# A change to a kernel

A Trainium2 kernel in raw Bass. Each change is traced through the code before it is run; then its result is given, and at the end why.

## The inputs

From the reference program:

~~~python
D_MODEL = 1024
BATCH = 1
SEQ = 256
DEPTH = 2
N_EVEN = (DEPTH + 1) // 2
N_ODD = DEPTH // 2
HEAD_DIM = 64
N_HEADS = D_MODEL // HEAD_DIM
N_KV_HEADS = 4
GROUP = N_HEADS // N_KV_HEADS
Q_WIDTH = N_HEADS * HEAD_DIM
KV_WIDTH = N_KV_HEADS * HEAD_DIM
QKV_WIDTH = Q_WIDTH + 2 * KV_WIDTH
WINDOW = 128
BLOCK = 128
NEG_INF = -1e30
POOL_WINDOWS = (2, 4, 8, 16)
N_POOL_GROUPS = len(POOL_WINDOWS)
POOL_GROUP_DIM = D_MODEL // N_POOL_GROUPS
D_FF = 2816
N_EXPERTS = 8
TOP_K = 2
D_FF_EXPERT = 3584
RMS_EPS = 1e-5
kernel_name = "hybrid_swa_sink_alibi_pool_moe_trunk"
_drawn_inputs = setup_inputs
def setup_inputs(seed: int = 0) -> dict:
    key = jax.random.key(seed)
    ks = jax.random.split(key, 24)
    f32 = jnp.float32
    nrm = lambda k, shape, scale: jax.random.normal(k, shape, f32) * scale
    gain = lambda k, shape: 1.0 + 0.05 * jax.random.normal(k, shape, f32)
    return {
        "x": jax.random.normal(ks[0], (BATCH, SEQ, D_MODEL), f32),
        "attn_norm": gain(ks[1], (N_EVEN, D_MODEL)),
        "attn_w_qkv": nrm(ks[2], (N_EVEN, D_MODEL, QKV_WIDTH), D_MODEL ** -0.5),
        "attn_sinks": nrm(ks[3], (N_EVEN, N_HEADS), 0.5),
        "attn_w_o": nrm(ks[4], (N_EVEN, Q_WIDTH, D_MODEL), Q_WIDTH ** -0.5),
        "ffn_norm": gain(ks[5], (N_EVEN, D_MODEL)),
        "ffn_w_gate": nrm(ks[6], (N_EVEN, D_MODEL, D_FF), D_MODEL ** -0.5),
        "ffn_w_up": nrm(ks[7], (N_EVEN, D_MODEL, D_FF), D_MODEL ** -0.5),
        "ffn_w_down": nrm(ks[8], (N_EVEN, D_FF, D_MODEL), D_FF ** -0.5),
        "pool_norm": gain(ks[9], (N_ODD, D_MODEL)),
        "pool_w": nrm(ks[10], (N_ODD, N_POOL_GROUPS, POOL_GROUP_DIM, POOL_GROUP_DIM), POOL_GROUP_DIM ** -0.5),
        "pool_scale": gain(ks[11], (N_ODD, D_MODEL)),
        "moe_norm": gain(ks[12], (N_ODD, D_MODEL)),
        "moe_w_router": nrm(ks[13], (N_ODD, D_MODEL, N_EXPERTS), D_MODEL ** -0.5),
        "moe_w_gate": nrm(ks[14], (N_ODD, N_EXPERTS, D_MODEL, D_FF_EXPERT), D_MODEL ** -0.5),
        "moe_w_up": nrm(ks[15], (N_ODD, N_EXPERTS, D_MODEL, D_FF_EXPERT), D_MODEL ** -0.5),
        "moe_w_down": nrm(ks[16], (N_ODD, N_EXPERTS, D_FF_EXPERT, D_MODEL), D_FF_EXPERT ** -0.5),
        "final_norm": gain(ks[17], (D_MODEL,)),
    }
def setup_inputs(seed=0):
    import zlib
    import numpy as np
    out = dict(_drawn_inputs(seed))
    spreads = {}
    factors = {}
    for name, (base, spread) in spreads.items():
        noise = np.random.default_rng([zlib.crc32(name.encode()), seed]).standard_normal(out[name].shape)
        drawn = base * np.exp(spread * noise) if base else spread * noise
        out[name] = __import__('jax').numpy.asarray(drawn.astype(out[name].dtype))
    for name, factor in factors.items():
        out[name] = (out[name] * factor).astype(out[name].dtype)
    return out
~~~

## The kernel

This version passes the check below. Parts that the changes do not touch are left out, as marked.

~~~python
from contextlib import ExitStack
import concourse.bass as bass
from concourse import mybir
F32 = mybir.dt.float32
I32 = mybir.dt.int32
U32 = mybir.dt.uint32
ALU = mybir.AluOpType
ACT = mybir.ActivationFunctionType
AX_X = mybir.AxisListType.X
P = 128
BANK = 512
D, S, T = 1024, 256, 2
KD = D // P
# ... lines 14 to 16 left out
NE, FE = 8, 3584
# ... lines 18 to 23 left out
FFN_TILES = (6, 6, 5, 5)
NFT = sum(FFN_TILES)
FH = FE // 2
FJ = FH // 4
NI = FH // P
ID = NI // 2
BASE, EXT = 64, 32
CAP = BASE + EXT
ROUNDS = -(-S // CAP)
NIT = ROUNDS * NE
# ... lines 34 to 38 left out
assert NFT * P == F0 and PER_IT % SLOTS == 0 and ID * D == SLOT and KD * 2 * FJ == SLOT
# ... lines 40 to 46 left out
class Steps:
    def __init__(self, eng, sem):
        self.eng, self.sem, self.n, self.loop = eng, sem, 0, 0
    def step(self, ins):
        ins.then_inc(self.sem, 1)
        self.n += 1
    def wait(self):
        self.eng.wait_ge(self.sem, self.n + self.loop)
    def link(self, ins):
        self.step(ins)
        self.wait()
def trunk_kernel(nc, x, norm_gains, attn_w_qkv, attn_sinks, attn_w_o, ffn_w_gate, ffn_w_up,
                 ffn_w_down, pool_w, pool_scale, moe_w_router, moe_w_gate,
                 moe_w_up, moe_w_down, final_norm, out):
    with ExitStack() as ctx:
        def sb(name, shape, dt=F32):
            return ctx.enter_context(nc.sbuf_tensor(name, shape, dt))
        def sem(name):
            return ctx.enter_context(nc.semaphore(name))
        bank = [ctx.enter_context(nc.psum_tensor(f"bank{i}", [P, BANK], F32)) for i in range(8)]
# ... lines 67 to 76 stand in the diff
        iota_f = sb("iota_f", [P, CAP])
        slot_id = sb("slot_id", [P, 2 * P])
        eps_t = sb("eps_t", [P, 1])
        warm = sb("warm", [P, 1])
        ssq = sb("ssq", [P, T])
        std = sb("std", [P, T])
        rstd = sb("rstd", [P, T])
        def part(t, at, *shape):
            n = 1
            for d in shape:
                n *= d
            v = t[:, at:at + n]
            if len(shape) == 2:
                v = v.rearrange("p (a b) -> p a b", a=shape[0])
            elif len(shape) == 3:
                v = v.rearrange("p (a b c) -> p a b c", a=shape[0], b=shape[1])
            elif len(shape) == 4:
                v = v.rearrange("p (a b c d) -> p a b c d", a=shape[0], b=shape[1], c=shape[2])
            return v
        prob = [part(ring[4], 2048 * u, 2, 4, 2 * P) for u in range(2)]
        pT = part(ring[4], 4096, 2, 2, 4, P)
        kT = part(ring[4], 6144, 2, S)
        vv = part(ring[4], 6656, T, KVW)
        hT = part(ring[5], 0, KD, S)
        qT = part(ring[5], 2048, 8, S)
        oT = part(ring[5], 4096, 8, S)
        dist = part(ring[5], 6144, 2 * P)
        iota_w = part(ring[5], 6400, 2 * P)
        iota_i = part(ring[5], 6656, 2 * P).bitcast(I32)
        aT = part(arena, 0, NFT, S)
        silu0 = part(arena, 5632, 2, S)
        band = part(arena, 6144, 4, S + P)
# ... lines 109 to 127 stand in the diff
        esink = sb("esink", [P, 2, 8])
        rden = sb("rden", [P, 2, 8])
        lg = sb("lg", [P, T, NE])
        top = sb("top", [P, T, 8])
        topi = sb("topi", [P, T, 8], U32)
        gate2 = sb("gate2", [P, T, 4])
        pick = sb("pick", [P, T, 2, NE])
        mask = sb("mask", [P, T, NE])
        comb = sb("comb", [P, T, NIT + 1])
        slot = sb("slot", [P, T, NIT + 1])
        cnt = sb("cnt", [P, NE])
        key = sb("key", [P, NE])
        ranked = sb("ranked", [P, NE])
        order = sb("order", [P, NE], U32)
        OVER, COL = NIT + 2, NIT + 3
        flagf = sb("flagf", [P, COL + NIT + 1])
        flags = sb("flags", [P, COL + NIT + 1], I32)
# ... lines 145 to 148 left out
        final_in = sem("final_in")
        full = [sem(f"full{i}") for i in range(SLOTS)]
        pool_step = sem("pool_step")
# ... lines 152 to 157 stand in the diff
        dist_ready = sem("dist_ready")
        zeros_ready = sem("zeros_ready")
        pw_scaled = sem("pw_scaled")
        egate_ready = sem("egate_ready")
        disp_part = sem("disp_part")
# ... lines 163 to 183 left out
        down0_done = sem("down0_done")
        pooled = sem("pooled")
# ... lines 186 to 196 left out
        disp_ready = sem("disp_ready")
        dispw_ready = sem("dispw_ready")
        gather_done = sem("gather_done")
        xg_ready = sem("xg_ready")
# ... lines 201 to 211 left out
        hidx_ready = sem("hidx_ready")
# ... lines 213 to 220 left out
        y_ready = sem("y_ready")
        yx_ready = sem("yx_ready")
        ctr_done = sem("ctr_done")
        sc_ready = sem("sc_ready")
        scat_done = sem("scat_done")
        xadd_done = sem("xadd_done")
# ... lines 227 to 267 left out
        def _(sp):
# ... lines 269 to 318 left out
            with sp.If(over > 0):
                for r in range(1, ROUNDS):
                    with sp.Fori(0, NE, 1) as i:
                        load_expert(i + r * NE, sp.value_load(flags[0:1, bass.ds(i + COL, 1)],
                                                              min_val=0, max_val=NE - 1))
                sp.wait_ge(gate_done, 4 * NIT)
                sp.wait_ge(gatex_done, 4 * NIT)
            with sp.Else():
# ... lines 327 to 335 left out
        def _(pool):
            own = Steps(pool, pool_step)
            def select(t, pattern, base, mult, op, fill):
                own.link(nc.gpsimd.affine_select(out=t, in_=t, compare_op=op, fill=fill, base=base,
                                                 pattern=pattern, channel_multiplier=mult))
            own.step(nc.gpsimd.memset(eps_t[:, :], EPS))
            own.link(nc.gpsimd.memset(ident[:, :], 0.0))
            nc.gpsimd.affine_select(out=ident[:, :], in_=ident[:, :], compare_op=ALU.not_equal, fill=1.0,
                                    base=0, pattern=[[-1, P]], channel_multiplier=1).then_inc(ident_ready, 1)
            pool.wait_ge(ident_ready, 1)
            own.link(nc.gpsimd.iota(iota_i, pattern=[[-1, 2 * P]], base=P, channel_multiplier=1))
            own.link(nc.gpsimd.tensor_copy(dist[:, :], iota_i))
# ... lines 348 to 356 stand in the diff
            for b in (0, P + BASE):
                own.link(nc.gpsimd.tensor_copy(slot_id[:, b:b + BASE], iota_f[:, 0:BASE]))
            for b in range(BASE, P + BASE, EXT):
                own.link(nc.gpsimd.tensor_copy(slot_id[:, b:b + EXT], iota_f[:, BASE:CAP]))
            own.link(nc.gpsimd.memset(flagf[:, :], 0.0))
            nc.gpsimd.memset(flagf[:, COL + NIT:COL + NIT + 1], float(NIT)).then_inc(const_ready, 1)
            pool.wait_ge(band_counts, 1)
            for g, w in enumerate(WINDOWS):
                b0 = band[:, g, 0:S]
                b1 = band[:, g, S:S + P]
                for b, n in ((b0, S), (b1, P)):
                    select(b, [[1, n]], 0, -1, ALU.is_ge, 0.0)
# ... lines 369 to 381 stand in the diff
            own = Steps(act, act_step)
            def preload(func):
                own.wait()
                own.step(nc.scalar.activation(warm[:, :], eps_t[:, :], func))
            act.wait_ge(ident_ready, 1)
            own.step(nc.scalar.activation(warm[:, :], eps_t[:, :], ACT.Sqrt))
            def norm(q, t):
# ... lines 389 to 392 left out
                own.link(nc.scalar.activation(nrm[:, t, :], xres[:, t, :], ACT.Square,
# ... lines 394 to 406 left out
            def exps(u, n):
                act.wait_ge(negm_ready, u + 1)
                w0 = P if n == 0 else 0
                for h in range(8):
                    pr = prob[u % 2][:, h // 4, h % 4, w0:]
                    own.step(nc.scalar.activation(pr, pr, ACT.Exp, bias=negm[:, u % 2, h:h + 1],
# ... lines 413 to 459 left out
            def flag(at):
                one = flags[0:1, at:at + 1] if isinstance(at, int) else flags[0:1, bass.ds(at, 1)]
                return act.value_load(one, min_val=0, max_val=1)
            def expert(it):
                ext = flag(it + 1)
                for j in range(4):
                    act.wait_ge(gate_done, 4 * it + j + 1)
                    if j >= 2:
                        act.wait_ge(hid_ready, 4 * it + j - 1)
                    nc.scalar.activation(sil[:, j % 2, :], bank[2 * (j % 2)][:, 0:FJ],
# ... lines 470 to 481 stand in the diff
                                             ACT.Copy).then_inc(oddu_ready, 1)
                    with act.Else():
                        act.sem_inc(oddg_ready, 1)
                        act.sem_inc(silx_ready, 1)
                        act.sem_inc(oddu_ready, 1)
                for b in (0, 2):
                    act.wait_ge(htr_done, 4 * it + b + 1)
                    i, n = 4 * b, min(4, NI - 4 * b)
                    nc.scalar.activation(hg[:, i:i + n, :],
                                         bank[HTR_BANK[b]][:, 0:n * P].rearrange("p (i s) -> p i s", i=n),
                                         ACT.Copy).then_inc(hgA_ready, 1)
                with act.If(ext > 0):
                    act.wait_ge(hxtr_done, 2 * it + 1)
                    nc.scalar.activation(hgx[:, 0:7, :],
                                         bank[6][:, 0:7 * 64].rearrange("p (i s) -> p i s", i=7),
                                         ACT.Copy).then_inc(hgxA_ready, 1)
                with act.Else():
                    act.sem_inc(hgxA_ready, 1)
                act.wait_ge(ctr_done, it + 2)
                nc.scalar.activation(sc[:, :, :], bank[4][:, :].rearrange("p (a q) -> p a q", a=4),
                                     ACT.Copy).then_inc(sc_ready, 1)
                act.wait_ge(down_done, 4 * it + 4)
                nc.scalar.activation(y[0:64, 0, :], bank[2][0:64, :], ACT.Copy).then_inc(y_ready, 1)
            for it in range(NE):
                expert(it)
            over = act.value_load(flags[0:1, OVER:OVER + 1], min_val=0, max_val=1)
            with act.If(over > 0):
                with act.Fori(NE, NIT, 1) as it:
                    expert(it)
            with act.Else():
                pass
            preload(ACT.Sqrt)
            for t in range(T):
                norm(4, t)
                act.wait_ge(rstd_ready, t + 1)
                nc.scalar.activation(out_rows(t)[:, BANK:D], out_rows(t)[:, BANK:D], ACT.Copy,
                                     scale=rstd[:, t:t + 1]).then_inc(out_ready, 1)
        @block.vector
        def _(dve):
# ... lines 521 to 526 left out
            def gained(dst, src, gi, n):
                g = gains[:, gi:gi + n].rearrange("p (k o) -> p k o", o=1)
                return nc.vector.tensor_tensor(dst, src, g.broadcast_to([P, n, dst.shape[2]]), ALU.mult)
# ... lines 530 to 536 left out
            def add_x(t, banks, wait, value):
                dve.wait_ge(wait, value)
                for h in range(2):
                    xs = xres[:, t, h * BANK:h * BANK + BANK]
                    ins = nc.vector.tensor_tensor(xs, bank[banks + 2 * t + h][:, :], xs, ALU.add)
                    if h == 0:
                        own.step(ins)
                    else:
                        own.wait()
                        ins.then_inc(x_ready, 1)
# ... lines 547 to 556 left out
            gained(router[:, :, :], router[:, :, :], 3 * KD, KD).then_inc(router_ready, 1)
# ... lines 558 to 562 left out
            own.wait()
            nc.vector.reciprocal(band[:, :, 0:S], band[:, :, 0:S]).then_inc(band_counts, 1)
            dve.wait_ge(dist_ready, 1)
            def scores(u, m, n):
# ... lines 567 to 571 left out
                for h in range(8):
                    slope = 2.0 ** (-8.0 * (8 * m + h + 1) / NH)
                    ins = nc.vector.scalar_tensor_tensor(
# ... lines 575 to 579 left out
                    else:
                        ins.then_inc(s_read, 1)
                own.wait()
# ... lines 583 to 615 left out
            own.wait()
            dve.sem_inc(pw_scaled, 1)
            def keep_poolT(t):
                for kh in range(2):
                    dve.wait_ge(pooled, 2 * t + kh + 1)
# ... lines 621 to 629 left out
            def add_mix(t, h):
                dve.wait_ge(mix_done if h else mixh_done, t + 1)
                xs = xres[:, t, h * BANK:h * BANK + BANK]
# ... lines 633 to 643 left out
            cols8 = iota_f[:, 0:NE].rearrange("p (t e) -> p t e", t=1).broadcast_to([P, T, NE])
            for t in range(T):
                dve.wait_ge(logits_done, t + 1)
                own.link(nc.vector.tensor_copy(lg[:, t, :], bank[4 + t][:, 0:NE]))
                own.link(nc.vector.max(top[:, t, :], lg[:, t, :]))
                own.link(nc.vector.max_index(topi[:, t, :], top[:, t, :], lg[:, t, :]))
                own.link(nc.vector.tensor_tensor(
                    pick[:, t, :, :], cols8,
                    topi[:, t, 0:2].rearrange("p (j o) -> p j o", o=1).broadcast_to([P, T, NE]), ALU.is_equal))
# ... lines 653 to 656 left out
            own.link(nc.vector.scalar_tensor_tensor(
                out=slot[:, :, 0:NE], in0=bank[0][:, 0:T * NE].rearrange("p (t e) -> p t e", t=T),
                scalar=1000.0, in1=mask[:, :, :], op0=ALU.add, op1=ALU.mult))
            own.link(nc.vector.tensor_scalar(slot[:, :, 0:NE], slot[:, :, 0:NE], -1000.0, None, ALU.add))
            def flag(at, top=1):
                one = flags[0:1, at:at + 1] if isinstance(at, int) else flags[0:1, bass.ds(at, 1)]
# ... lines 663 to 686 stand in the diff
            own.link(nc.vector.tensor_copy(cnt[:, :], bank[1][:, 0:NE]))
            own.link(nc.vector.scalar_tensor_tensor(out=key[:, :], in0=iota_f[:, 0:NE], scalar=-1.0 / 16,
                                                    in1=cnt[:, :], op0=ALU.mult, op1=ALU.add))
            own.link(nc.vector.tensor_scalar(key[:, 0:1], key[:, 0:1], 1000.0, None, ALU.add))
            own.link(nc.vector.max(ranked[:, :], key[:, :]))
            own.link(nc.vector.max_index(order[:, :], ranked[:, :], key[:, :]))
            own.link(nc.vector.tensor_scalar(ranked[:, 0:1], ranked[:, 0:1], -1000.0, None, ALU.add))
# ... lines 694 to 697 left out
            for r in range(ROUNDS):
                own.step(nc.vector.tensor_scalar(turns(flagf[:, COL + r * NE:COL + r * NE + NE]), by_rank,
                                                 float(r * NE), None, ALU.add))
                own.step(nc.vector.tensor_scalar(turns(flagf[:, 1 + r * NE:1 + r * NE + NE]), fullest,
                                                 CAP * r + BASE + 0.5, None, ALU.is_gt))
            own.link(nc.vector.reduce_max(flagf[:, OVER:OVER + 1], cnt[:, :], axis=AX_X))
# ... lines 704 to 710 stand in the diff
            own.link(nc.vector.tensor_tensor(gate2[:, :, 3], gate2[:, :, 1], gate2[:, :, 2], ALU.mult))
            for t in range(T):
                own.link(nc.vector.tensor_scalar(comb[:, t, 0:NE], pick[:, t, 0, :], gate2[:, t, 2:3],
                                                 None, ALU.mult))
                own.link(nc.vector.scalar_tensor_tensor(
                    out=comb[:, t, 0:NE], in0=pick[:, t, 1, :], scalar=gate2[:, t, 3:4],
                    in1=comb[:, t, 0:NE], op0=ALU.mult, op1=ALU.add))
            for r in range(1, ROUNDS):
                own.step(nc.vector.tensor_copy(comb[:, :, r * NE:r * NE + NE], comb[:, :, 0:NE]))
                own.step(nc.vector.tensor_scalar(slot[:, :, r * NE:r * NE + NE], slot[:, :, 0:NE],
                                                 float(CAP * r), None, ALU.subtract))
# ... lines 722 to 728 stand in the diff
                dve.wait_ge(xadd_done, 4 * it + 4)
                for t in range(T):
                    nc.vector.tensor_scalar(dispw[:, t, :], slot_id[:, :], slot[:, t, bass.ds(col, 1)],
                                            comb[:, t, bass.ds(col, 1)], ALU.is_equal,
                                            ALU.mult).then_inc(dispw_ready, 1)
                for j in range(4):
                    js = slice(j * FJ, j * FJ + FJ)
                    dve.wait_ge(up_done, 4 * it + j + 1)
                    dve.wait_ge(sil_ready, 4 * it + j + 1)
                    nc.vector.tensor_tensor(hid[:, js], bank[2 * (j % 2) + 1][:, 0:FJ], sil[:, j % 2, :],
# ... lines 739 to 764 stand in the diff
                                          bank[HTR_BANK[b]][:, 0:n * P].rearrange("p (i s) -> p i s", i=n)
                                          ).then_inc(hgV_ready, 1)
                with dve.If(ext > 0):
                    dve.wait_ge(hxtr_done, 2 * it + 2)
                    nc.vector.tensor_copy(hgx[:, 7:14, :],
                                          bank[7][:, 0:7 * 64].rearrange("p (i s) -> p i s", i=7)
                                          ).then_inc(hgxV_ready, 1)
                with dve.Else():
                    dve.sem_inc(hgxV_ready, 1)
                dve.wait_ge(down_done, 4 * it + 4)
                nc.vector.tensor_copy(y[64:128, 1, :], bank[2][64:128, :]).then_inc(y_ready, 1)
                with dve.If(ext > 0):
                    dve.wait_ge(downx_done, 4 * it + 4)
                    for h in range(2):
                        hp = slice(64 - 64 * h, 128 - 64 * h)
                        nc.vector.tensor_copy(y[hp, h, :], bank[3][hp, :]).then_inc(yx_ready, 1)
                with dve.Else():
                    dve.sem_inc(yx_ready, 2)
            def final(n, t):
                if t == 0:
                    dve.wait_ge(xadd_done, 4 * n + 4)
                scattered(n, t, (6, 0)[t])
                dve.wait_ge(xadd_done, 4 * n + 2 * t + 6)
                dve.sem_inc(x_ready, 1)
            for it in range(NE):
# ... lines 790 to 797 stand in the diff
            dve.wait_ge(x_ready, 3 * T + 1)
            dve.wait_ge(final_in, 16)
            own.step(nc.vector.tensor_tensor(out_rows(0), xres[:, 0, :], final_b, ALU.mult))
            with dve.If(over > 0):
                final(NIT, 1)
            with dve.Else():
                final(NE, 1)
            dve.wait_ge(x_ready, 3 * T + 2)
            for t in range(T):
                if t == 1:
                    own.step(nc.vector.tensor_tensor(out_rows(1), xres[:, 1, :], final_b, ALU.mult))
                dve.wait_ge(std_ready, 4 * T + t + 1)
                own.wait()
                nc.vector.reciprocal(rstd[:, t:t + 1], std[:, t:t + 1]).then_inc(rstd_ready, 1)
                dve.wait_ge(rstd_ready, t + 1)
                nc.vector.tensor_scalar(out_rows(t)[:, 0:BANK], out_rows(t)[:, 0:BANK], rstd[:, t:t + 1],
                                        None, ALU.mult).then_inc(out_ready, 1)
        @block.tensor
        def _(pe):
            mm = nc.tensor.matmul
            def chunk_landed(n):
                pe.wait_ge(full[ready_at[n][0]], ready_at[n][1])
            def transposes(q, banks, ts=range(T)):
                for t in ts:
                    pe.wait_ge(nrm_ready, T * q + t + 1)
                    for kh in range(2):
                        for k in range(4):
                            c = (4 * kh + k) * P
                            last = nc.tensor.transpose(bank[banks + 2 * t + kh][:, k * P:k * P + P],
                                                       nrm[:, t, c:c + P], ident[:, :])
# ... lines 828 to 963 left out
            for j, n in enumerate(FFN_TILES):
# ... lines 965 to 971 left out
                for t, f in order:
# ... lines 973 to 975 left out
                    if j == 3 and f == n - 1 and t == 0:
                        last.then_inc(down0_done, 1)
                last.then_inc(down0_done, 1)
                u += n
            def pool_mix(t, src):
                for kh in range(2):
# ... lines 982 to 987 left out
                    if src == t:
                        last.then_inc(pooled, 1)
# ... lines 990 to 1000 left out
            def map_groups(t, half):
                pe.wait_ge(poolT_ready, 2 * t + half + 1)
                for g in (2 * half, 2 * half + 1):
                    for k in range(2):
                        last = mm(bank[4 + 2 * t + half][:, (g % 2) * 2 * P:(g % 2 + 1) * 2 * P],
                                  poolT[:, 2 * g + k, t * P:t * P + P], w[:, 2 * g + k, :],
                                  start=k == 0, stop=k == 1)
                last.then_inc(mix_done if half else mixh_done, 1)
# ... lines 1009 to 1019 left out
            def logits(t):
                for k in range(KD):
                    if k % 4 == 0:
                        pe.wait_ge(rT_ready, 2 * t + k // 4 + 1)
                    last = mm(bank[4 + t][:, 0:NE], rT[:, k, t * P:t * P + P], router[:, k, :],
# ... lines 1025 to 1031 left out
            map_groups(1, 1)
            pe.wait_ge(router_ready, 1)
            pe.wait_ge(const_ready, 1)
            logits(0)
# ... lines 1036 to 1041 stand in the diff
            keep_busy(6)
            pe.wait_ge(mask_ready, 2)
            mm(bank[0][:, NE:2 * NE], upper[:, :], mask[:, 1, :], start=False, stop=True).then_inc(rank_done, 1)
# ... lines 1045 to 1059 stand in the diff
                        mm(bank[banks + h][:, :], sc[:, T * h + t, :], y[:, h, :],
                           start=True, stop=True).then_inc(scat_done, 1)
                with pe.Else():
                    for h in range(2):
# ... lines 1064 to 1070 stand in the diff
                    if j >= 2:
                        pe.wait_ge(hid_ready if up else sil_ready, 4 * it + j - 1)
                    elif j == 1:
# ... lines 1074 to 1083 stand in the diff
                        pe.sem_inc(upx_done if up else gatex_done, 1)
                    with pe.Else():
                        pass
                with pe.If(ext > 0):
                    for up in range(2):
                        w = ring[moe_slot(2 * j + up)][:, :].rearrange("p (k h c) -> p k h c", k=KD, h=2)
                        if j >= 1:
                            pe.wait_ge(upx_ready if up else gatex_ready, 4 * it + j)
                        elif not up:
                            pe.wait_ge(sc_ready, it + 1)
# ... lines 1094 to 1100 stand in the diff
                    pass
# ... lines 1102 to 1121 stand in the diff
                    for i in range(4 * b, min(4 * b + 4, NI)):
# ... lines 1123 to 1129 stand in the diff
                            c = (7 * b + i) * P
                            last = nc.tensor.transpose(bank[6 + b][:, i * 64:i * 64 + 64],
                                                       hidx[0:64, c:c + P], ident[0:64, 0:64])
                        last.then_inc(hxtr_done, 1)
                with pe.Else():
# ... lines 1135 to 1142 left out
                last.then_inc(ctr_done, 1)
                for d in range(4):
# ... lines 1145 to 1147 left out
                    half, i0 = d // 2, (d % 2) * ID
                    for i in range(ID):
                        for h in range(2):
                            last = mm(bank[2][64 * h:64 * h + 64, :],
                                      hg[:, i0 + i, half * BASE:half * BASE + BASE],
                                      w[:, i, h * BANK:h * BANK + BANK],
                                      start=d == 0 and i == 0, stop=d == 3 and i == ID - 1)
                    last.then_inc(down_done, 1)
                    with pe.If(ext < 1):
                        pe.sem_inc(downx_done, 1)
                    with pe.Else():
# ... lines 1159 to 1161 left out
                    with pe.If(ext > 0):
                        pe.wait_ge(hgxA_ready, it + 1)
                        pe.wait_ge(hgxV_ready, it + 1)
                        for ii in range(NI):
                            w = cols(moe_slot(c - 1 + ii // ID), ID, D)
                            for h in range(2):
                                q = 64 - 64 * h + 32 * (ii % 2)
                                last = mm(bank[3][q:q + 32, :], hgx[:, ii, half * EXT:half * EXT + EXT],
                                          w[:, ii % ID, h * BANK:h * BANK + BANK],
                                          start=half == 0 and ii < 2, stop=half == 1 and ii >= NI - 2)
                            if ii % ID == ID - 1:
                                last.then_inc(downx_done, 1)
                    with pe.Else():
                        pass
            def final(n):
                ext = pe.value_load(flags[0:1, n:n + 1], min_val=0, max_val=1)
# ... lines 1178 to 1187 stand in the diff
            for it in range(NE):
                extp, ext = ext, flag(it + 1)
# ... lines 1190 to 1197 stand in the diff
_INS = ["x", "norm_gains", "attn_w_qkv", "attn_sinks", "attn_w_o", "ffn_w_gate", "ffn_w_up",
        "ffn_w_down", "pool_w", "pool_scale", "moe_w_router", "moe_w_gate",
        "moe_w_up", "moe_w_down", "final_norm"]
_NORMS = ("attn_norm", "ffn_norm", "pool_norm", "moe_norm")
def _laid_out(inputs):
# ... lines 1203 to 1205 left out
    laid["attn_w_qkv"] = laid["attn_w_qkv"].reshape(KD, P, 3, BANK).transpose(2, 1, 0, 3)
    laid["attn_w_o"] = laid["attn_w_o"].reshape(2, 2, 4, HD, D).transpose(0, 1, 3, 2, 4).reshape(2, P, 4, D)
    at = [sum(FFN_TILES[:j]) for j in range(4)]
    for name in ("ffn_w_gate", "ffn_w_up"):
        w = laid[name].reshape(KD, P, F0).transpose(1, 0, 2)
        laid[name] = np.concatenate([w[:, :, f * P:(f + n) * P].reshape(-1) for f, n in zip(at, FFN_TILES)])
    w = laid["ffn_w_down"].reshape(NFT, P, D).transpose(1, 0, 2)
    laid["ffn_w_down"] = np.concatenate([w[:, f:f + n].reshape(-1) for f, n in zip(at, FFN_TILES)])
    laid["pool_w"] = laid["pool_w"].reshape(KD, P, 2 * P).transpose(1, 0, 2)
    for name in ("moe_w_gate", "moe_w_up"):
        w = laid[name].reshape(NE, KD, P, 2, 4, FJ).transpose(0, 4, 2, 1, 3, 5)
        laid[name] = w.reshape(NE, 4, P, SLOT)
    laid["moe_w_down"] = laid["moe_w_down"].reshape(NE, 4, ID, P, D).transpose(0, 1, 3, 2, 4).reshape(NE, 4, P, SLOT)
    return laid
def kernel(**inputs):
# ... lines 1221 to 1227 stand in the diff
        a = np.ascontiguousarray(laid[name])
        arrays[name] = a
        args.append(nc.dram_tensor(name, a.shape, mybir.dt.from_np(a.dtype), kind="ExternalInput").ap())
# ... lines 1231 to 1234 left out
~~~

## The check

Each version is built for the chip and then run in the instruction-level simulator with its race detector on. The run must end, and the outputs must be finite and agree with the reference within bounds. A version can fail by a data race, a semaphore race, a deadlock, NaN or inf, wrong values, a read of memory that it has not written, or a refusal by the build. The simulator fills memory that was never written with NaN and refuses most reads of bytes that still belong to an earlier tile.

## Change 1, to the kernel above

~~~diff
--- before.py
+++ after.py
@@ -67,10 +67,8 @@
         ring = [sb(f"ring{i}", [P, SLOT]) for i in range(SLOTS)]
         xres = sb("xres", [P, T, D])
         nrm = sb("nrm", [P, T, D])
-        arena = sb("arena", [P, 7680])
+        arena = sb("arena", [P, 8000])
         ident = sb("ident", [P, P])
-        upper = sb("upper", [P, P])
-        ones = sb("ones", [P, P])
         gains = sb("gains", [P, 4 * KD])
         sinks_b = sb("sinks_b", [P, NH])
         router = sb("router", [P, KD, NE])
@@ -109,19 +107,21 @@
         poolT = part(arena, 0, KD, S)
         rT = part(arena, 2048, KD, S)
         scale_b = part(ring[1], 4096, D)
-        xg = part(arena, 0, KD, CAP)
-        hid = part(arena, 768, FH)
-        hg = part(arena, 768, NI, P)
-        hidx = part(arena, 768 + FH, FH)
-        hgx = part(arena, 768 + FH, NI, BASE)
-        at = 768 + 2 * FH
+        upper = part(arena, 4096, P)
+        ones = part(arena, 4096 + P, P)
+        xg = part(arena, 0, KD, 2 * CAP)
+        hid = part(arena, KD * 2 * CAP, FH)
+        hg = part(arena, KD * 2 * CAP, NI, P)
+        hidx = part(arena, KD * 2 * CAP + FH, FH)
+        hgx = part(arena, KD * 2 * CAP + FH, NI, BASE)
+        at = KD * 2 * CAP + 2 * FH
         sil = part(arena, at, 2, FJ)
-        silx = part(arena, at + 2 * FJ, 2, FJ)
-        y = part(arena, at + 4 * FJ, 2, BANK)
-        sc = part(arena, at + 4 * FJ + 2 * BANK, 4, P)
-        assert at + 4 * FJ + 3 * BANK == 7680
+        silx = part(arena, at + 2 * FJ, FJ)
+        y = part(arena, at + 3 * FJ, 2, BANK)
+        sc = part(arena, at + 3 * FJ + 2 * BANK, 4, P)
+        assert at + 3 * FJ + 3 * BANK == 8000
         final_b = part(ring[4], 0, D)
-        disp = sb("disp", [P, T, CAP])
+        disp = sb("disp", [P, T, 2 * CAP])
         dispw = sb("dispw", [P, T, 2 * P])
         negm = sb("negm", [P, 2, 8])
         rsum = sb("rsum", [P, 2, 8])
@@ -152,6 +152,7 @@
         dve_step = sem("dve_step")
         act_step = sem("act_step")
         const_ready = sem("const_ready")
+        tri_ready = sem("tri_ready")
         band_counts = sem("band_counts")
         band_ready = sem("band_ready")
         ident_ready = sem("ident_ready")
@@ -348,9 +349,6 @@
             select(dist[:, :], [[-1, 2 * P]], P, 1, ALU.is_ge, FAR)
             select(dist[:, :], [[1, 2 * P]], -1, -1, ALU.is_ge, FAR)
             nc.gpsimd.memset(cnt[:, :], 0.0).then_inc(dist_ready, 1)
-            own.step(nc.gpsimd.memset(ones[:, :], 1.0))
-            own.link(nc.gpsimd.memset(upper[:, :], 1.0))
-            select(upper[:, :], [[1, P]], 0, -1, ALU.is_gt, 0.0)
             own.link(nc.gpsimd.iota(iota_i, pattern=[[1, 2 * P]], base=0, channel_multiplier=0))
             own.link(nc.gpsimd.tensor_copy(iota_w, iota_i))
             own.link(nc.gpsimd.tensor_copy(iota_f[:, :], iota_w[:, 0:CAP]))
@@ -369,13 +367,13 @@
                     select(b, [[-1, n]], w - 1, 1, ALU.is_ge, 0.0)
                     own.link(nc.gpsimd.tensor_tensor(b[:, 0:P], b[:, 0:P], ident[:, :], ALU.subtract))
             nc.gpsimd.memset(slot[:, :, NIT:NIT + 1], -1.0).then_inc(band_ready, 1)
-            pool.wait_ge(pooled, 2 * T)
-            own.step(nc.gpsimd.memset(y[:, :, :], 0.0))
-            own.step(nc.gpsimd.memset(comb[:, :, NIT:NIT + 1], 0.0))
-            own.wait()
-            nc.gpsimd.memset(sc[:, :, :], 0.0).then_inc(zeros_ready, 1)
-            pool.wait_ge(zeros_ready, 1)
-            for done, n in ((y_ready, 2), (yx_ready, 2), (sc_ready, 1), (ctr_done, 1), (xadd_done, 4)):
+            pool.wait_ge(down0_done, 5)
+            own.step(nc.gpsimd.memset(ones, 1.0))
+            own.link(nc.gpsimd.memset(upper, 1.0))
+            nc.gpsimd.affine_select(out=upper, in_=upper, compare_op=ALU.is_gt, fill=0.0, base=0,
+                                    pattern=[[1, P]], channel_multiplier=-1).then_inc(tri_ready, 1)
+            nc.gpsimd.memset(comb[:, :, NIT:NIT + 1], 0.0).then_inc(zeros_ready, 1)
+            for done, n in ((y_ready, 2), (yx_ready, 2), (sc_ready, 1), (ctr_done, 1), (scat_done, 4), (xadd_done, 8)):
                 pool.sem_inc(done, n)
         @block.scalar
         def _(act):
@@ -470,12 +468,12 @@
                                          ACT.Silu).then_inc(sil_ready, 1)
                     with act.If(ext > 0):
                         act.wait_ge(gatex_done, 4 * it + j + 1)
-                        if j >= 2:
-                            act.wait_ge(hidx_ready, 4 * it + j - 1)
-                        nc.scalar.activation(silx[0:64, j % 2, :], bank[4][64:128, 0:FJ],
+                        if j >= 1:
+                            act.wait_ge(hidx_ready, 4 * it + j)
+                        nc.scalar.activation(silx[0:64, :], bank[4][64:128, 0:FJ],
                                              ACT.Copy).then_inc(oddg_ready, 1)
                         act.wait_ge(gatex_ready, 4 * it + j + 1)
-                        nc.scalar.activation(silx[0:64, j % 2, :], silx[0:64, j % 2, :],
+                        nc.scalar.activation(silx[0:64, :], silx[0:64, :],
                                              ACT.Silu).then_inc(silx_ready, 1)
                         act.wait_ge(upx_done, 4 * it + j + 1)
                         nc.scalar.activation(hidx[0:64, j * FJ:j * FJ + FJ], bank[5][64:128, 0:FJ],
@@ -663,24 +661,30 @@
                 return dve.value_load(one, min_val=0, max_val=top)
             def column(it):
                 return flag(it + COL, NIT)
-            def dispatch(col):
+            def dispatch(col, side):
                 for t in range(T):
-                    nc.vector.tensor_scalar(disp[:, t, :], iota_f[:, 0:CAP], slot[:, t, bass.ds(col, 1)],
-                                            None, ALU.is_equal).then_inc((disp_part, disp_ready)[t], 1)
-            def keep_xg(n):
+                    nc.vector.tensor_scalar(disp[:, t, side * CAP:side * CAP + CAP], iota_f[:, 0:CAP],
+                                            slot[:, t, bass.ds(col, 1)], None,
+                                            ALU.is_equal).then_inc((disp_part, disp_ready)[t], 1)
+            def keep_xg(e, side):
                 for h in range(2):
-                    dve.wait_ge(gather_done, 2 * n + h - 1)
-                    ins = gained(xg[:, 4 * h:4 * h + 4, :],
-                                 bank[6 + h][:, 0:4 * CAP].rearrange("p (k s) -> p k s", k=4),
-                                 3 * KD + 4 * h, 4)
-                    ins.then_inc(xg_ready, 1)
+                    dve.wait_ge(gather_done, 2 * e + h + 1)
+                    gained(xg[:, 4 * h:4 * h + 4, side * CAP:side * CAP + CAP],
+                           bank[6 + h][:, 0:4 * CAP].rearrange("p (k s) -> p k s", k=4),
+                           3 * KD + 4 * h, 4).then_inc(xg_ready, 1)
+            def keep_pair(e, half):
+                for b in range(2):
+                    k = 4 * half + 2 * b
+                    dve.wait_ge(gather_done, 2 * e + 2 * half + b + 1)
+                    gained(xg[:, k:k + 2, :], bank[6 + b][:, 0:4 * CAP].rearrange("p (k s) -> p k s", k=2),
+                           3 * KD + k, 2).then_inc(xg_ready, 1)
             def scattered(n, t, banks=6):
                 for h in range(2):
                     dve.wait_ge(scat_done, 2 * (n * T + t) + h + 1)
                     hs = slice(h * BANK, h * BANK + BANK)
                     nc.vector.tensor_tensor(xres[:, t, hs], bank[banks + h][:, :], xres[:, t, hs],
                                             ALU.add).then_inc(xadd_done, 1)
-            dispatch(0)
+            dispatch(0, 0)
             own.link(nc.vector.tensor_tensor(gate2[:, :, 0], top[:, :, 1], top[:, :, 0], ALU.subtract))
             nc.vector.tensor_tensor(gate2[:, :, 0], gate2[:, :, 0], rstd[:, :], ALU.mult).then_inc(gap_ready, 1)
             dve.wait_ge(rank_done, 2)
@@ -704,7 +708,7 @@
             own.link(nc.vector.tensor_scalar(flagf[:, OVER:OVER + 1], flagf[:, OVER:OVER + 1],
                                              float(CAP), None, ALU.is_gt))
             nc.vector.tensor_copy(flags[:, :], flagf[:, :]).then_inc(flags_ready, 1)
-            keep_xg(1)
+            keep_xg(0, 0)
             dve.wait_ge(egate_ready, 1)
             own.link(nc.vector.tensor_scalar(gate2[:, :, 2], gate2[:, :, 1], 1.0, None, ALU.add))
             own.link(nc.vector.reciprocal(gate2[:, :, 2], gate2[:, :, 2]))
@@ -722,7 +726,7 @@
             own.wait()
             dve.wait_ge(flags_ready, 1)
             dve.wait_ge(zeros_ready, 1)
-            def expert(it):
+            def expert(it, looped=False):
                 ext = flag(it + 1)
                 dve.wait_ge(ctr_done, it + 1)
                 col = column(it)
@@ -739,26 +743,39 @@
                                             ALU.mult).then_inc(hid_ready, 1)
                     with dve.If(ext > 0):
                         dve.wait_ge(oddg_ready, 4 * it + j + 1)
-                        nc.vector.tensor_tensor(silx[0:64, j % 2, :], bank[4][0:64, 0:FJ], silx[0:64, j % 2, :],
+                        nc.vector.tensor_tensor(silx[0:64, :], bank[4][0:64, 0:FJ], silx[0:64, :],
                                                 ALU.add).then_inc(gatex_ready, 1)
                         dve.wait_ge(oddu_ready, 4 * it + j + 1)
                         nc.vector.tensor_tensor(hidx[0:64, js], bank[5][0:64, 0:FJ], hidx[0:64, js],
                                                 ALU.add).then_inc(upx_ready, 1)
                         dve.wait_ge(silx_ready, 4 * it + j + 1)
                         dve.wait_ge(upx_ready, 4 * it + j + 1)
-                        nc.vector.tensor_tensor(hidx[0:64, js], hidx[0:64, js], silx[0:64, j % 2, :],
+                        nc.vector.tensor_tensor(hidx[0:64, js], hidx[0:64, js], silx[0:64, :],
                                                 ALU.mult).then_inc(hidx_ready, 1)
                     with dve.Else():
                         dve.sem_inc(gatex_ready, 1)
                         dve.sem_inc(upx_ready, 1)
                         dve.sem_inc(hidx_ready, 1)
-                    if j < 2:
+                    if j < 2 and (looped or it > 0):
                         scattered(it, j)
-                    if j == 1:
+                    if j == 1 and looped:
                         dve.wait_ge(gather_done, 2 * it + 2)
-                        dispatch(column(it + 1))
-                keep_xg(it + 2)
+                        dispatch(column(it + 1), 0)
+                    elif j == 1 and it == 0:
+                        dve.wait_ge(gather_done, 2)
+                        dispatch(column(1), 1)
+                    elif j == 1 and it % 2 and it < NE - 1:
+                        dve.wait_ge(gather_done, 2 * it + 2)
+                        dispatch(column(it + 1), 0)
+                        dispatch(column(it + 2), 1)
+                pair = not looped and it % 2 == 1 and it < NE - 1
+                if looped:
+                    keep_xg(it + 1, 0)
+                elif it == 0:
+                    keep_xg(1, 1)
                 for b in (1, 3):
+                    if pair:
+                        keep_pair(it + 1, b // 2)
                     i, n = 4 * b, min(4, NI - 4 * b)
                     dve.wait_ge(htr_done, 4 * it + b + 1)
                     nc.vector.tensor_copy(hg[:, i:i + n, :],
@@ -790,8 +807,10 @@
                 expert(it)
             over = dve.value_load(flags[0:1, OVER:OVER + 1], min_val=0, max_val=1)
             with dve.If(over > 0):
+                dispatch(column(NE), 0)
+                keep_xg(NE, 0)
                 with dve.Fori(NE, NIT, 1) as it:
-                    expert(it)
+                    expert(it, looped=True)
                 final(NIT, 0)
             with dve.Else():
                 final(NE, 0)
@@ -1036,6 +1055,7 @@
             raw_transposes(1)
             keep_busy(4)
             logits(1)
+            pe.wait_ge(tri_ready, 1)
             pe.wait_ge(mask_ready, 1)
             mm(bank[0][:, 0:NE], upper[:, :], mask[:, 0, :], start=True, stop=True)
             mm(bank[0][:, NE:2 * NE], ones[:, :], mask[:, 0, :], start=True, stop=False)
@@ -1045,15 +1065,33 @@
             mm(bank[1][:, 0:NE], ones[:, :], mask[:, 0, :], start=True, stop=False)
             mm(bank[1][:, 0:NE], ones[:, :], mask[:, 1, :], start=False, stop=True).then_inc(rank_done, 1)
             keep_busy(4)
-            def gather(n):
-                pe.wait_ge(disp_ready, n)
-                pe.wait_ge(disp_part, n)
+            def gather(e, side):
+                pe.wait_ge(disp_ready, e + 1)
+                pe.wait_ge(disp_part, e + 1)
                 for k in range(KD):
                     for t in range(T):
                         last = mm(bank[6 + k // 4][:, (k % 4) * CAP:(k % 4) * CAP + CAP],
-                                  nrm[:, t, k * P:k * P + P], disp[:, t, :], start=t == 0, stop=t == 1)
+                                  nrm[:, t, k * P:k * P + P], disp[:, t, side * CAP:side * CAP + CAP],
+                                  start=t == 0, stop=t == 1)
                     if k % 4 == 3:
                         last.then_inc(gather_done, 1)
+            def gather_pair(e, half, second):
+                def tokens(n):
+                    for k in range(4 * half, 4 * half + 4):
+                        at = (k % 2) * 2 * CAP
+                        for t in range(T):
+                            last = mm(bank[6 + k % 4 // 2][:, at:at + n], nrm[:, t, k * P:k * P + P],
+                                      disp[:, t, 0:n], start=t == 0, stop=t == 1)
+                        if k % 2:
+                            last.then_inc(gather_done, 1)
+                pe.wait_ge(disp_ready, e + 2)
+                pe.wait_ge(disp_part, e + 2)
+                if half:
+                    pe.wait_ge(xg_ready, 2 * e + 2)
+                with pe.If(second > 0):
+                    tokens(2 * CAP)
+                with pe.Else():
+                    tokens(CAP + BASE)
             def scatter(ext, n, t, banks):
                 with pe.If(ext > 0):
                     for h in range(2):
@@ -1064,7 +1102,8 @@
                         hp = slice(64 * h, 64 * h + 64)
                         mm(bank[banks + h][:, :], sc[hp, T * h + t, :], y[hp, h, :],
                            start=True, stop=True).then_inc(scat_done, 1)
-            def gate_up(it, j, ext):
+            def gate_up(it, j, ext, looped):
+                side = 0 if looped else (it % 2) * CAP
                 for up in range(2):
                     c = 2 * j + up
                     pe.wait_ge(full[moe_slot(c)], moe_full(it, c))
@@ -1074,10 +1113,13 @@
                         pe.wait_ge(yx_ready if up else y_ready, 2 * it + 2)
                     w = ring[moe_slot(c)][:, :].rearrange("p (k h c) -> p k h c", k=KD, h=2)
                     for k in range(KD):
-                        if j == 0 and up == 0 and k % 4 == 0:
-                            pe.wait_ge(xg_ready, 2 * it + k // 4 + 1)
+                        if j == 0 and up == 0 and (looped or it < 2):
+                            if k % 4 == 0:
+                                pe.wait_ge(xg_ready, 2 * it + k // 4 + 1)
+                        elif j == 0 and up == 0 and k % 2 == 0:
+                            pe.wait_ge(xg_ready, 4 * (it // 2) + k // 2 + 1)
                         for h in range(2):
-                            last = mm(bank[2 * (j % 2) + up][64 * h:64 * h + 64, 0:FJ], xg[:, k, 0:BASE],
+                            last = mm(bank[2 * (j % 2) + up][64 * h:64 * h + 64, 0:FJ], xg[:, k, side:side + BASE],
                                       w[:, k, h, :], start=k == 0, stop=k == KD - 1)
                     last.then_inc(up_done if up else gate_done, 1)
                     with pe.If(ext < 1):
@@ -1094,7 +1136,7 @@
                         for k in range(KD):
                             for h in range(2):
                                 q = 64 * (k % 2) + 32 * h
-                                last = mm(bank[4 + up][q:q + 32, 0:FJ], xg[:, k, BASE:CAP], w[:, k, h, :],
+                                last = mm(bank[4 + up][q:q + 32, 0:FJ], xg[:, k, side + BASE:side + CAP], w[:, k, h, :],
                                           start=k < 2, stop=k >= KD - 2)
                         last.then_inc(upx_done if up else gatex_done, 1)
                 with pe.Else():
@@ -1102,20 +1144,31 @@
             def flag(at):
                 one = flags[0:1, at:at + 1] if isinstance(at, int) else flags[0:1, bass.ds(at, 1)]
                 return pe.value_load(one, min_val=0, max_val=1)
-            def expert(it, extp, ext):
-                gate_up(it, 0, ext)
-                pe.wait_ge(y_ready, 2 * it + 2)
-                pe.wait_ge(yx_ready, 2 * it + 2)
-                pe.wait_ge(sc_ready, it + 1)
-                scatter(extp, it, 0, 6)
-                gate_up(it, 1, ext)
-                pe.wait_ge(xadd_done, 4 * it + 6)
-                scatter(extp, it, 1, 6)
-                gate_up(it, 2, ext)
-                gate_up(it, 3, ext)
+            def expert(it, extp, ext, looped=False):
+                gate_up(it, 0, ext, looped)
+                behind = looped or it > 0
+                if behind:
+                    pe.wait_ge(y_ready, 2 * it + 2)
+                    pe.wait_ge(yx_ready, 2 * it + 2)
+                    pe.wait_ge(sc_ready, it + 1)
+                    scatter(extp, it, 0, 6)
+                gate_up(it, 1, ext, looped)
+                if behind:
+                    pe.wait_ge(xadd_done, 4 * it + 6)
+                    scatter(extp, it, 1, 6)
+                gate_up(it, 2, ext, looped)
+                gate_up(it, 3, ext, looped)
+                pair = not looped and it % 2 == 1 and it < NE - 1
                 pe.wait_ge(xadd_done, 4 * it + 8)
-                gather(it + 2)
+                if looped:
+                    gather(it + 1, 0)
+                elif it == 0:
+                    gather(1, 1)
+                elif pair:
+                    second = flag(it + 2)
                 for b in range(4):
+                    if pair and b % 2 == 0:
+                        gather_pair(it + 1, b // 2, second)
                     pe.wait_ge(hid_ready, 4 * it + min(b + 3, 4) if b < 2 else 4 * it + 4)
                     if b >= 2:
                         pe.wait_ge(hidx_ready, 4 * it + 4)
@@ -1123,7 +1176,10 @@
                         last = nc.tensor.transpose(bank[HTR_BANK[b]][:, (i % 4) * P:(i % 4) * P + P],
                                                    hid[:, i * P:i * P + P], ident[:, :])
                     last.then_inc(htr_done, 1)
-                pe.wait_ge(xg_ready, 2 * it + 4)
+                if looped:
+                    pe.wait_ge(xg_ready, 2 * it + 4)
+                elif it < NE - 1:
+                    pe.wait_ge(xg_ready, 4 * ((it + 1) // 2) + 4)
                 with pe.If(ext > 0):
                     for b in range(2):
                         for i in range(7):
@@ -1178,10 +1234,10 @@
                 pe.wait_ge(sc_ready, n + 1)
                 pe.wait_ge(y_ready, 2 * n + 2)
                 pe.wait_ge(yx_ready, 2 * n + 2)
-                pe.wait_ge(xg_ready, 2 * n + 2)
+                pe.wait_ge(xg_ready, 2 * n + 2 if n > NE else 2 * n)
                 scatter(ext, n, 0, 6)
                 scatter(ext, n, 1, 0)
-            gather(1)
+            gather(0, 0)
             pe.wait_ge(flags_ready, 1)
             pe.wait_ge(zeros_ready, 1)
             ext = flag(0)
@@ -1190,8 +1246,9 @@
                 expert(it, extp, ext)
             over = pe.value_load(flags[0:1, OVER:OVER + 1], min_val=0, max_val=1)
             with pe.If(over > 0):
+                gather(NE, 0)
                 with pe.Fori(NE, NIT, 1) as it:
-                    expert(it, flag(it), flag(it + 1))
+                    expert(it, flag(it), flag(it + 1), looped=True)
                 final(NIT)
             with pe.Else():
                 final(NE)
@@ -1221,7 +1278,7 @@
     import numpy as np
     import concourse.bacc as bacc
     from concourse.bass_utils import run_bass_kernel_spmd
-    nc = bacc.Bacc("TRN2", target_bir_lowering=False, num_devices=1, dynamic_dma_scratch_size=1024)
+    nc = bacc.Bacc("TRN2", target_bir_lowering=False, num_devices=1, dynamic_dma_scratch_size=512)
     laid = _laid_out(inputs)
     arrays, args = {}, []
     for name in _INS:
~~~

### Trace

1. Hunks in order.
 - `arena` grows from 7680 to 8000 floats. `upper` and `ones` stop being own tensors and become arena 4096..4352.
 - `xg` doubles to [P, 8, 192], the later arena views shift, and `silx` goes to one buffer. `disp` doubles.
 - `tri_ready` is new. Pool builds the triangle after `down0_done`, no longer zeroes `y` and `sc`, and pre-counts `scat_done` by 4 and `xadd_done` by 8.
 - ACT uses the single `silx` with a wait on `hidx_ready`.
 - DVE gets sided `dispatch`/`keep_xg`, a new `keep_pair`, and skips the scatter at it=0.
 - PE gets sided `gather`, a new `gather_pair`, and new waits in `gate_up`, `expert` and `final`.
 - `dynamic_dma_scratch_size` goes from 1024 to 512.

2. Arena. KD*2*CAP = 8*192 = 1536. `hid` is 1536..3328, `hidx` 3328..5120, `sil` 5120..6016, `silx` 6016..6464, `y` 6464..7488, `sc` 7488..8000. The assert holds: 5120+1344+1536 = 8000.

3. Space in bytes per partition.
 - Six rings (indices to 5 are visible, though SLOTS is not printed) take 6*28672 = 172032. `xres` and `nrm` add 16384 and `arena` 32000, giving 220416.
 - `ident` 512, `gains` 128, `sinks_b` 64, `router` 256, `iota_f` 384, `slot_id` 1024, `disp` 1536 and `dispw` 2048 give 226368.
 - The small tiles come to about 1650, so about 228016. With 512 of scratch, if that unit is bytes per partition, the sum is 228528 against 229376.
 - The old sum on the same terms was 226992+1024 = 228016. Lines 145 to 148 and any allocator padding are unseen, so about 850 bytes remain on the printed lines. No overflow shows, but the fit is tight.

4. Does the triangle land on live bytes? `aT` covers 0..5632, so 4096..4352 is its tile 16. Pool does `pool.wait_ge(down0_done, 5)`. The four FFN tiles give one increment each, and `if j == 3 and f == n - 1 and t == 0` adds one, so 5 means the last down matmul. The Trainium skill's TensorE page says matmuls complete in program order, so all `aT` reads are over. `rT` ends at 4096 and `poolT` at 2048.

5. `ones` is stepped, `upper` is linked, and the link waits for both. The select on `upper` then raises `tri_ready`, which PE awaits before the first printed use. Later writers of those bytes are `hidx` writes, after `upx_done`, which PE raises behind the rank matmuls. Whether `keep_busy` reads `ones` is left out of the print.

6. Who writes `y` and `sc` before their first read, now that the memsets are gone? At it=0, `behind` is false and no scatter runs. At it=1 PE waits `y_ready` 4, `yx_ready` 4 and `sc_ready` 2, met by Pool's 2, 2, 1 plus expert 0's copies. With ext=0 the scatter reads only `y[hp, h, :]`, exactly the halves ACT and DVE write; with ext=1 DVE fills the others. Nothing unwritten is read. `band` under these bytes has been consumed by earlier PE matmuls.

7. Counts of the scatter semaphores. Pool gives `scat_done` 4 and `xadd_done` 8. At it=0 DVE needs xadd 4 and PE needs 8: both met. At it=1 DVE needs xadd 8, PE raises scat 5, 6, DVE waits for 5, 6 and raises xadd to 10, PE's `4 * it + 6` = 10 passes, then 12 meets `4 * it + 8`. At it=7 the total reaches 36, and `final` asks 4*8+4 = 36. Pool's increments cannot mix with later ones: DVE has waited on `xadd_done` before it raises it, PE has waited on 8 before it raises `scat_done`, and Pool's scat increment precedes its xadd increment. ACT's `sc_ready` follows `ctr_done` 2, behind Pool's own.

8. Single `silx`. For j≥1 ACT waits `hidx_ready` 4*it+j, so DVE has finished reading j-1. At j=0 there is no such wait: can ACT overwrite what the previous iteration's j=3 product reads? ACT first waited `htr_done` 4*it'+3 for b=2, and PE raises that only after `pe.wait_ge(hidx_ready, 4 * it + 4)`. That line orders it. DVE's product for j=1 precedes its scatter and dispatch waits, so no cycle arises.

9. Gather counts.
 - gather(0,0) makes `gather_done` 2 and gather(1,1) makes 4. The pair at it=1 makes 8, at it=3 12, at it=5 16.
 - `keep_pair(2,0)` waits 5, 6; half 1 waits 7, 8. At it=5, e=6 waits 13..16.
 - `disp_ready` is 1, 2, then 4 for the pair's `e + 2` = 4; the last pair needs 8 and gets 8. In the overflow path dispatch(NE) makes 9, and gather(8) asks 9; then gather(9) asks 10 after the loop's dispatch.
 - `disp` side 1 at it=0 is untouched by gather(0). At it=1 both sides are rewritten after `gather_done` 4.

10. `xg_ready`: 2, 4, 6, 8, ... `gather_pair` half 1 waits 2e+2 = 6 for e=2, which is half 0 evacuated. `gate_up` at it=2 waits 5..8, at it=3 the same values, at it=6 13..16, in the loop at it=8 17, 18. The wait before the ext transposes into banks 6 and 7 is 4, 8, 8, 12, 12, 16, 16, matching. `final(8)` asks 16, `final(24)` asks 50 after 25 gathers.

11. Pair deadlock question. PE runs gather half 0, b=0, b=1, then half 1. DVE runs `keep_pair` half 0 before its `htr_done` wait for b=1, then half 1 before b=3. Neither waits on a later step of the other. `xg` overwrites follow `gather_done`, which follows all of that expert's gate/up matmuls in PE order.

12. Bank 6 and 7 ranges: two k of 192 columns are 384, inside 512. Bank reuse: scatter results are drained by the xadd wait before the gather.

13. `second = flag(it + 2)`. Expert it uses `flag(it + 1)`, so this is the flag of expert it+1, the first of the pair, while `tokens(CAP + BASE)` drops columns 64..95 of the second. Could the first have no extension and the second have one? Turns are filled from `ranked`, sorted downward, through `turns(...)` at left-out lines 694 to 697. Expert 0 is forced first and is not in a pair. In plain order the second never has the larger count. If `turns` is a plain interleaving view of the ranks, an odd turn still holds a later rank than the even one before it. Then a zero flag of the first implies zero of the second, and the test is merely generous. An order that put lighter turns first would give wrong rows; the printed lines do not show one.

14. With the short branch, `keep_pair` still reads PSUM columns 160..191 and 352..383. Were they written? Scatter at it=1 wrote the whole of banks 6 and 7, `bank[banks + h][:, :]`, 512 columns. The PSUM page says `first_mm` clears bits, not data, so the values are finite leftovers, landing in `xg` columns that only the second's ext path reads.

15. Weighing. All counters and aliases close. The riskiest access is the truncated second side in `gather_pair`, closed by the downward sort in `nc.vector.max(ranked[:, :], key[:, :])` provided `turns` keeps it within pairs. Next is the SBUF margin. The forecast is a pass, with wrong values and a space refusal as the remaining risks.

Verdict before the run: it passes the check (chance of passing: 76 in 100).

### Result

The version passed the check.

## Why change 1 passed

A near version deadlocked:

~~~text
DeadlockException: Deadlock detected!
simulate(): machine quiescent with 22 timeline(s) still parked — deadlock:
  Core 0: PE waits for DVE, DVE waits for PE.
  The program has branches, so an instruction said to be still to come may never run.
  Core 0: PE is stuck at I-4867 (Matmult, kernel.py:1121): xg_ready (Sem162) is 2 and must be >= 4. DVE I-2380 (TensorTensor, kernel.py:527) would add 1, but comes 55 instructions after I-2290, where DVE is stuck; 17 more instructions would add to it.
[cut]
~~~

From that version to this one:

~~~diff
--- before.py
+++ after.py
@@ -1114,6 +1114,7 @@
                     w = ring[moe_slot(c)][:, :].rearrange("p (k h c) -> p k h c", k=KD, h=2)
                     for k in range(KD):
-                        if j == 0 and up == 0 and (looped or it < 2) and k % 4 == 0:
-                            pe.wait_ge(xg_ready, 2 * it + k // 4 + 1)
+                        if j == 0 and up == 0 and (looped or it < 2):
+                            if k % 4 == 0:
+                                pe.wait_ge(xg_ready, 2 * it + k // 4 + 1)
                         elif j == 0 and up == 0 and k % 2 == 0:
                             pe.wait_ge(xg_ready, 4 * (it // 2) + k // 2 + 1)
~~~

The change makes `gate_up` wait on `xg_ready` in two ways: per four k values for single gathers, per two for pairs. Expert 0 is the fragile spot. Before its `gate_up`, only `keep_xg(0, 0)` has run, so `xg_ready` is 2.

In this version `if j == 0 and up == 0 and (looped or it < 2):` takes expert 0 for every k. The inner `if k % 4 == 0:` then waits 1 at k=0 and 2 at k=4. Expert 1 waits 3 and 4, met after `keep_xg(1, 1)`.

In the near version `k % 4 == 0` stood in the outer condition. At it=0, k=2 and k=6 fell into the `elif`, whose target is `4 * (it // 2) + k // 2 + 1`: 2 at k=2, which is met, and 4 at k=6. The message says the same: "xg_ready (Sem162) is 2 and must be >= 4".

The next additions come from `keep_xg(1, 1)` on DVE, after expert 0's j loop. That loop needs `up_done`, which PE raises only after this matmul; DVE is likely parked there; the part of the message shown does not name its wait. The rule comes from the code: a wait target must be reachable from increments that do not depend on what the waiter does after the wait. The message confirms it.

On a chip. No chip run of this version is shown, and a pass in the simulator leaves that open.

The trace in hindsight. The forecast was right, but the place that broke in the near version was not tested. Step 10 decides the semaphore, and its first `gate_up` target is "`gate_up` at it=2 waits 5..8". It gives no targets for it=0 (1, 2) or it=1 (3, 4) and does not follow k=2 or k=6 past the `elif`, so "All counters and aliases close" in step 15 claimed more than was counted.

Step 5 is false in "Later writers of those bytes are `hidx` writes": `hgx` covers 3328..4224 and so also `upper`'s 4096..4224. Those writes follow `hxtr_done`, so the order holds.

Steps 3 and 13 rested on left-out lines. The pass settles the build's space doubt, and step 13's ordering doubt for this check's inputs only.

To carry over. When a wait's granularity is split between cases by `if`/`elif`, run every k of the first iterations and check that no index falls through to the other case's target. A modulus test in the outer condition can send it there.
